# A change to a kernel

A Trainium2 kernel in Tile. Each change is traced through the code before it is run; then its result is given, and at the end why.

## The inputs

From the reference program:

~~~python
D_MODEL = 2048
BATCH = 1
SEQ = 256
DEPTH = 2
HEAD_DIM = 128
BRANCH_HEADS = 4
BRANCH_WIDTH = BRANCH_HEADS * HEAD_DIM
N_BRANCH = 4
A_KV_HEADS = 2
A_HALF_WINDOW = 128
B_WIN_ROWS = 8
B_WIN_COLS = 16
C_PATTERNS = ((128, 1), (512, 4), (2048, 16))
C_GROUPS = len(C_PATTERNS)
C_KV_HEADS = BRANCH_HEADS
D_KV_HEADS = 2
GRID_W = 64
ROPE_THETA = 10000.0
Q_BLOCK = 128
NORM_EPS = 1e-6
F32 = jnp.float32
IN_SPLITS = (
    BRANCH_WIDTH, A_KV_HEADS * HEAD_DIM, A_KV_HEADS * HEAD_DIM, BRANCH_WIDTH,
    BRANCH_WIDTH, BRANCH_WIDTH, BRANCH_WIDTH, BRANCH_WIDTH,
    C_GROUPS * BRANCH_WIDTH, C_KV_HEADS * HEAD_DIM, C_KV_HEADS * HEAD_DIM, BRANCH_WIDTH,
    BRANCH_WIDTH, D_KV_HEADS * HEAD_DIM, D_KV_HEADS * HEAD_DIM, BRANCH_WIDTH,
    N_BRANCH * D_MODEL,
)
IN_WIDTH = sum(IN_SPLITS)
IN_OFFSETS = tuple(int(o) for o in np.cumsum(IN_SPLITS)[:-1])
kernel_name = 'hybrid_gated_four_mixer_encoder'
_drawn_inputs = setup_inputs
def setup_inputs(seed: int = 0) -> dict:
    key = jax.random.key(seed)
    ks = jax.random.split(key, 11)
    nrm = jax.random.normal
    return {
        'x': nrm(ks[0], (BATCH, SEQ, D_MODEL), F32),
        'norm_g': 1.0 + 0.02 * nrm(ks[1], (DEPTH, D_MODEL), F32),
        'w_in': nrm(ks[2], (DEPTH, D_MODEL, IN_WIDTH), F32) * D_MODEL ** -0.5,
        'gate_b': 0.1 * nrm(ks[3], (DEPTH, N_BRANCH, D_MODEL), F32),
        'a_sink': 0.5 * nrm(ks[4], (DEPTH, BRANCH_HEADS), F32),
        'b_rpb': 0.1 * nrm(ks[5], (DEPTH, BRANCH_HEADS, 2 * B_WIN_ROWS - 1, 2 * B_WIN_COLS - 1), F32),
        'd_q_norm': 1.0 + 0.02 * nrm(ks[6], (DEPTH, HEAD_DIM), F32),
        'd_k_norm': 1.0 + 0.02 * nrm(ks[7], (DEPTH, HEAD_DIM), F32),
        'w_branch': nrm(ks[8], (DEPTH, N_BRANCH, BRANCH_WIDTH, D_MODEL), F32) * BRANCH_WIDTH ** -0.5,
        'w_out': nrm(ks[9], (DEPTH, D_MODEL, D_MODEL), F32) * D_MODEL ** -0.5,
        'final_norm_g': 1.0 + 0.02 * nrm(ks[10], (D_MODEL,), F32),
    }
def setup_inputs(seed=0):
    import zlib
    import numpy as np
    out = dict(_drawn_inputs(seed))
    spreads = {}
    factors = {'norm_g': 8.0,
     'gate_b': 8.0,
     'a_sink': 8.0,
     'b_rpb': 6.749,
     'd_q_norm': 8.0,
     'd_k_norm': 8.0,
     'final_norm_g': 2.865}
    for name, (base, spread) in spreads.items():
        noise = np.random.default_rng([zlib.crc32(name.encode()), seed]).standard_normal(out[name].shape)
        drawn = base * np.exp(spread * noise) if base else spread * noise
        out[name] = __import__('jax').numpy.asarray(drawn.astype(out[name].dtype))
    for name, factor in factors.items():
        out[name] = (out[name] * factor).astype(out[name].dtype)
    return out
~~~

## The kernel

This version passes the check below.

~~~python
from contextlib import ExitStack
import numpy as np
import concourse.bass as bass
import concourse.tile as tile
from concourse import mybir
from concourse._compat import with_exitstack
F32 = mybir.dt.float32
F32R = mybir.dt.float32r
BF16 = mybir.dt.bfloat16
AF = mybir.ActivationFunctionType
ALU = mybir.AluOpType
AX = mybir.AxisListType
PSUM = bass.MemoryType.PSUM
P = 128
SEQ = 256
D = 2048
KT = D // P
DEPTH = 2
HD = 128
GRID_W = 64
ROWS = SEQ // GRID_W
EPS = 1e-6
SCALE = HD ** -0.5
NEG = -1e30
NSUB = 640
OFF = {"aq": 0, "ak": 512, "av": 768, "az": 1024, "bq": 1536, "bk": 2048, "bv": 2560, "bz": 3072,
       "cq": 3584, "ck": 5120, "cv": 5632, "cz": 6144, "dq": 6656, "dk": 7168, "dv": 7424, "dz": 7680,
       "g": 8192}
BR = "ABCD"
TOK = (np.arange(SEQ) % 64) * 4 + np.arange(SEQ) // 64
DPERM = np.r_[0:32, 64:96, 32:64, 96:128]
def unit_list(layer):
    u = []
    def proj(*names):
        u.extend(("M", n, 0) for n in names)
    def gates(x):
        for n in range(4):
            u.append(("G", x, n))
            u.append(("R", x, n))
    proj("ck", "cv", "cq0", "cq1", "cq2", "cz")
    proj("akdk", "avdv", "aq", "az")
    gates("C")
    proj("dq", "dz")
    gates("A")
    proj("bk", "bv", "bq", "bz")
    gates("D")
    gates("B")
    for n in range(4):
        u.append(("P", "o", n))
    return u
def unit_subs(kind):
    return 2 if kind == "R" else 8
def sub_list(layer):
    subs = [(ui, si) for ui, (kind, _, _) in enumerate(unit_list(layer)) for si in range(unit_subs(kind))]
    if layer == 0:
        subs.remove((1, 0))
        subs.insert(1, (1, 0))
    return subs
@with_exitstack
def encoder_kernel(ctx: ExitStack, tc: tile.TileContext, a: dict, out: bass.AP):
    nc = tc.nc
    LD = 4
    LS = 2
    NBUSY = 8
    const = ctx.enter_context(tc.tile_pool(name="const", bufs=1))
    per = ctx.enter_context(tc.tile_pool(name="per", bufs=1))
    stp = ctx.enter_context(tc.tile_pool(name="stp", bufs=13))
    wpool = ctx.enter_context(tc.tile_pool(name="wpool", bufs=4))
    wk = ctx.enter_context(tc.tile_pool(name="wk", bufs=2))
    sm = ctx.enter_context(tc.tile_pool(name="sm", bufs=3))
    ps_main = ctx.enter_context(tc.tile_pool(name="ps_main", bufs=2, space=PSUM))
    ps_sc = ctx.enter_context(tc.tile_pool(name="ps_sc", bufs=2, space=PSUM))
    ps_tp = ctx.enter_context(tc.tile_pool(name="ps_tp", bufs=2, space=PSUM))
    uid = [0]
    def nm(s):
        uid[0] += 1
        return f"{s}_{uid[0]}"
    def st(dt=F32):
        return stp.tile([P, 4, SEQ], dt, tag="st", name=nm("st"))
    def f32(ap):
        return ap.bitcast(F32)
    raw_q = {}
    wstate = {}
    def dma_w(j):
        if j < NSUB:
            t = wpool.tile([P, 1024], F32, tag="raw", name=nm("raw"))
            nc.sync.dma_start(t, a["w"][j])
            raw_q[j] = t
    def split_w(j):
        if j < NSUB:
            raw = raw_q.pop(j)
            hi = wpool.tile([P, 1024], F32R, tag="whi", name=nm("whi"), bufs=3)
            lo = wpool.tile([P, 1024], F32R, tag="wlo", name=nm("wlo"), bufs=3)
            for c in (slice(0, 512), slice(512, 1024)) if j == 0 else (slice(0, 1024),):
                halves(raw[:, c], hi[:, c], lo[:, c])
            wstate[j] = (hi, lo)
    NV = DEPTH * (KT + 4)
    x0 = st().rearrange("p a b -> p (a b)")[:, 0:NV + 2 * SEQ]
    vec = const.tile([P, NV], F32, name="vec")
    xT = {0: x0[:, NV:].rearrange("p (k t) -> p k t", k=2)}
    xm = [per.tile([P, 2, 512], F32, name=f"xm{n}") for n in range(4)]
    def dma_x(i):
        if 0 < i < 8:
            xT[i] = st()[:, 0:2, :]
            nc.sync.dma_start(xT[i], a["x"][:, 2 * i:2 * i + 2, :])
    nc.sync.dma_start(x0, a["x0"])
    raw_q[0] = wpool.tile([P, 1024], F32, tag="raw", name=nm("raw"))
    for q in range(2):
        c = slice(q * 512, (q + 1) * 512)
        nc.sync.dma_start(raw_q[0][:, c], a["w"][0][:, c])
    dma_w(1)
    for j in range(2, LD):
        dma_x(j - 1)
        dma_w(j)
    ones = const.tile([P, P], F32, name="ones")
    nc.vector.memset(ones, 1.0)
    warm = const.tile([P, 1], F32, name="warm")
    zero = const.tile([P, 1], F32, name="zero")
    def sqrt_table(col):
        nc.scalar.activation(warm, col, AF.Sqrt)
        nc.vector.tensor_scalar(zero, warm, -1.0, None, ALU.is_lt)
    sqrt_table(ones[:, 0:1])
    busy = ps_sc.tile([P, 512], F32, tag="sc", name=nm("busy"))
    for i in range(NBUSY):
        nc.tensor.matmul(busy[:, 0:P], ones, ones, start=True, stop=True)
    nc.vector.tensor_copy(vec, x0[:, 0:NV])
    g_sb = vec[:, 0:DEPTH * KT].rearrange("p (l k) -> p l k", l=DEPTH)
    sink = vec[:, DEPTH * KT:].rearrange("p (l h) -> p l h", l=DEPTH)
    nsink = const.tile([P, DEPTH, 4], F32, name="nsink")
    nc.vector.tensor_scalar(nsink, sink, -1.0, None, ALU.mult)
    tab = const.tile([P, 640], F32, name="tab")
    ident = tab[:, 0:128]
    cos1, sin1 = (tab[:, c:c + 256].rearrange("p (b d) -> p b d", b=2) for c in (128, 384))
    msk = const.tile([P, 1664], BF16, name="msk")
    cmask = msk[:, 0:1024].rearrange("p (b m) -> p b m", b=2)
    amask = msk[:, 1024:1536].rearrange("p (b m) -> p b m", b=2)
    bmask = msk[:, 1536:1664].rearrange("p (b m) -> p b m", b=2)
    def squares(ss, n, blk):
        s = wk.tile([P, 512], F32, tag="t2", name=nm("sq"))
        nc.scalar.activation(s, xm[n][:, blk, :], AF.Square, accum_out=ss[:, blk, n:n + 1])
        return s
    def rsqrt(v, n, tag):
        s = sm.tile([P, n], F32, tag="rs" + tag, name=nm("rs"))
        y = sm.tile([P, n], F32, tag="ry" + tag, name=nm("ry"))
        nc.scalar.activation(s, v, AF.Sqrt, bias=zero)
        nc.vector.reciprocal(y, s)
        nc.vector.scalar_tensor_tensor(s, y, -0.5, y, op0=ALU.mult, op1=ALU.mult)
        nc.vector.tensor_tensor(s, s, v, op=ALU.mult)
        nc.vector.scalar_tensor_tensor(y, s, 1.5, y, op0=ALU.add, op1=ALU.mult)
        return y
    hs = {}
    def h_tile(n):
        hs[n] = per.tile([P, 2, 4, SEQ], F32R, tag=f"h{n}", name=nm("h"))
        return hs[n]
    def h_split(layer, kt, x):
        t = hs[kt // 4][:, :, kt % 4, :]
        g = g_sb[:, layer, kt:kt + 1] if layer else x0[:, kt:kt + 1]
        halves(x, t[:, 0, :], t[:, 1, :], g)
    def mm3(o, ah, al, bh, bl, start, stop):
        nc.tensor.matmul(o, ah, bh, start=start, stop=False)
        nc.tensor.matmul(o, ah, bl, start=False, stop=False)
        nc.tensor.matmul(o, al, bh, start=False, stop=stop)
    def mm_m(outs, hi, lo, sh, sl, kt0, nk, lo_last=False):
        h3 = hi.rearrange("p (k m) -> p k m", k=2)
        l3 = lo.rearrange("p (k m) -> p k m", k=2)
        for k in range(2 if lo_last else 0):
            kt = kt0 + k
            for a, b in ((sh, h3), (sl, h3), (sh, l3)):
                for blk, o in outs:
                    nc.tensor.matmul(o, a(kt)[:, blk * P:(blk + 1) * P], b[:, k, :],
                                     start=kt == 0 and a is sh and b is h3, stop=kt == nk - 1 and b is l3)
        for k in range(0 if lo_last else 2):
            kt = kt0 + k
            for blk, o in outs:
                s = slice(blk * P, (blk + 1) * P)
                mm3(o, sh(kt)[:, s], sl(kt)[:, s], h3[:, k, :], l3[:, k, :], kt == 0, kt == nk - 1)
    S = {}
    def layer_stats(layer, ss):
        t = sm.tile([P, 2, 2], F32, tag="ssp", name=nm("ssp"))
        v = sm.tile([P, 2], F32, tag="ssv", name=nm("ssv"))
        nc.vector.tensor_tensor(t, ss[:, :, 0:2], ss[:, :, 2:4], op=ALU.add)
        nc.vector.tensor_tensor(v, t[:, :, 0], t[:, :, 1], op=ALU.add)
        nc.vector.tensor_scalar(v, v, 1.0 / D, EPS, ALU.mult, ALU.add)
        S["rc"] = rsqrt(v, 2, "x")
        ev = sm.tile([P, 2], F32, tag="ev", name=nm("ev"))
        nc.vector.tensor_scalar(ev, v, EPS, None, ALU.mult)
        S["ev"] = ev
        S["rcq"] = sm.tile([P, 2], F32, tag="rcq", name=nm("rcq"))
        nc.vector.tensor_scalar(S["rcq"], S["rc"], SCALE, None, ALU.mult)
    def d_tables(layer, w):
        t = wk.tile([P, 2, 2, 2, HD], F32, tag="u", name=nm("dx"), bufs=1)
        nc.sync.dma_start(t[:, 0].rearrange("p t b d -> p (t b d)"), a["tabx"])
        g = t[:, 1, 0, 0, :]
        nc.sync.dma_start(g, a["dn"][layer, w].partition_broadcast(P))
        o = sm.tile([P, 2, 2, HD], F32, tag="dt", name=nm("dt"), bufs=1)
        for i, c, c2, n in ((0, 0, 0, HD), (1, 0, 64, 64), (1, 64, 0, 64)):
            nc.vector.tensor_tensor(o[:, i, :, c:c + n], t[:, 0, i, :, c:c + n],
                                    g[:, c2:c2 + n].unsqueeze(1).to_broadcast([P, 2, n]), op=ALU.mult)
        S["dt"] = o[:, 0], o[:, 1]
    def rope(ps, dst, blk, cos, sin, scale=None):
        n = ps.shape[-1]
        t = wk.tile([P, 512], F32, tag="t1", name=nm("t1"), bufs=1)[:, 0:n]
        u, o, t3 = (y.rearrange("p (h d) -> p h d", d=HD) for y in (ps, dst, t))
        def mul(out, x, tb, c, w):
            y = tb[:, blk, c:c + w].unsqueeze(1).to_broadcast([P, n // HD, w])
            if scale is None:
                nc.vector.tensor_tensor(out, x, y, op=ALU.mult)
            else:
                nc.vector.scalar_tensor_tensor(out, x, scale, y, op0=ALU.mult, op1=ALU.mult)
        mul(o, u, cos, 0, HD)
        for c in (0, 64):
            mul(t3[:, :, c:c + 64], u[:, :, 64 - c:128 - c], sin, c, 64)
        nc.vector.tensor_tensor(dst, dst, t, op=ALU.add)
    def halves(u, hi, lo, scale=None):
        if scale is None:
            nc.scalar.activation(hi, u, AF.Copy)
            nc.vector.tensor_tensor(lo, u, f32(hi), op=ALU.subtract)
        else:
            nc.scalar.activation(hi, u, AF.Copy, scale=scale)
            nc.vector.scalar_tensor_tensor(lo, u, scale, f32(hi), op0=ALU.mult, op1=ALU.subtract)
    def ev_v(ps, key):
        S[key] = [vview(st(F32R)), vview(st(F32R))]
        for blk in range(2):
            hi, lo = (t[:, blk, :] for t in S[key])
            halves(ps[:, blk, :], hi, lo, S["rc"][:, blk:blk + 1])
    def vview(t):
        return t.rearrange("p a b -> p (a b)").rearrange("p (k m) -> p k m", k=2)
    def turn(u, dst, post, done=None):
        x = u.rearrange("p b (h d) -> p h b d", d=HD)
        y = dst.rearrange("p h (b t) -> p h b t", b=2)
        def f(c):
            for a in range(0, P, 32):
                nc.vector.transpose(y[c:c + 32, :, :, a:a + 32], x[a:a + 32, :, :, c:c + 32])
            if c == 96 and done:
                done()
        post.extend(lambda c=c: f(c) for c in range(0, P, 32))
    def ev_M(layer, name, ps, post):
        rc = [S["rcq" if name[1] == "q" and name[0] != "d" else "rc"][:, blk:blk + 1] for blk in range(2)]
        x, kind = name[0].upper(), name[1]
        if kind == "v":
            ev_v(ps, {"avdv": "avdv", "bv": "Bv", "cv": "Cv"}[name])
            if x == "B":
                b_mask()
            return
        u = wk.tile([P, 2, 512], F32, tag="u", name=nm("u"), bufs=1)
        key = x + name[1:]
        for blk in range(2):
            p, o = ps[:, blk, :], u[:, blk, :]
            if kind == "z":
                s = wk.tile([P, 512], F32, tag="t2", name=nm("zs"))
                nc.scalar.activation(s, p, AF.Sigmoid, scale=rc[blk])
                nc.vector.scalar_tensor_tensor(o, p, rc[blk], s, op0=ALU.mult, op1=ALU.mult)
            elif x == "B":
                nc.scalar.activation(o, p, AF.Copy, scale=rc[blk])
            elif x == "C" or name == "aq":
                rope(p, o, blk, cos1, sin1, rc[blk])
            elif name == "akdk":
                rope(p[:, 0:256], o[:, 0:256], blk, cos1, sin1, rc[blk])
                d_squares(p[:, 256:512], 4, blk)
                if blk == 0:
                    S["dku"] = per.tile([P, 2, 256], F32, tag="dku", name=nm("dku"))
                rope(p[:, 256:512], S["dku"][:, blk, :], blk, *S["dt"])
            else:
                d_squares(p, 0, blk)
                rope(p, o, blk, *S["dt"])
        if name == "akdk":
            k_pair("A", u[:, :, 0:256], post)
        elif x == "C" or kind == "z":
            S[key] = st()
            turn(u, S[key], post)
        else:
            S[key + "h"], S[key + "l"] = st(F32R), st(F32R)
            if x == "D":
                d_norms()
                k_pair("D", S["dku"], post)
            turn_split(u, S[key + "h"], S[key + "l"], post)
    def turned(n=4):
        return wk.tile([P, 4, SEQ], F32, tag="T", name=nm("T"), bufs=1)[:, 0:n, :]
    def turn_split(u, hi, lo, post):
        t = turned(hi.shape[1])
        turn(u, t, post, lambda: halves(t, hi, lo))
    def k_pair(x, u, post):
        t = st(F32R)
        S[x + "kh"], S[x + "kl"] = t[:, 0:2, :], t[:, 2:4, :]
        turn_split(u, S[x + "kh"], S[x + "kl"], post)
    def d_squares(p, c, blk):
        n = p.shape[-1] // HD
        if c == 4 and blk == 0:
            S["dv"] = sm.tile([P, 2, 6], F32, tag="dv", name=nm("dv"))
        s = wk.tile([P, 512], F32, tag="t2", name=nm("dsq"))[:, 0:n * HD]
        nc.scalar.activation(s, p, AF.Square)
        nc.vector.tensor_reduce(S["dv"][:, blk, c:c + n], s.rearrange("p (h d) -> p h d", d=HD), axis=AX.X, op=ALU.add)
    def d_norms():
        dv = S["dv"]
        for blk in range(2):
            nc.vector.tensor_scalar(dv[:, blk, :], dv[:, blk, :], 1.0 / HD, S["ev"][:, blk:blk + 1], ALU.mult, ALU.add)
        f = rsqrt(dv.rearrange("p b h -> p (b h)"), 12, "d").rearrange("p (b h) -> p b h", b=2)
        fq = sm.tile([P, 2, 4], F32, tag="fq", name=nm("fq"))
        nc.vector.tensor_scalar(fq, f[:, :, 0:4], SCALE, None, ALU.mult)
        S["fq"] = fq
        for blk in range(2):
            for h in range(2):
                k = S["dku"][:, blk, h * HD:(h + 1) * HD]
                nc.vector.tensor_scalar(k, k, f[:, blk, 4 + h:5 + h], None, ALU.mult)
    def head_v(x, h):
        if x == "A":
            return S["avdv"], (h // 2) * HD
        if x == "D":
            return S["avdv"], 256 + (h // 2) * HD
        return S[x + "v"], h * HD
    def attn_slots(x, layer):
        items = [(h, blk) for h in range(4) for blk in range(2)]
        I = {}
        H = {}
        def s1(t):
            h, blk = items[t]
            qs = slice(blk * P, (blk + 1) * P)
            sc = ps_sc.tile([P, 512], F32, tag="sc", name=nm("sc"))
            if x == "C":
                kt = S["Ck"][:, h, :]
                nc.tensor.matmul(sc[:, 0:SEQ], S["Cq0"][:, h, qs], kt, start=True, stop=True)
                nc.tensor.matmul(sc[:, 256:384], S["Cq1"][:, h, qs], kt[:, qs], start=True, stop=True)
                nc.tensor.matmul(sc[:, 384:512], S["Cq2"][:, h, qs], kt[:, qs], start=True, stop=True)
            else:
                kv = h // 2 if x in "AD" else h
                mm3(sc[:, 0:SEQ], S[x + "qh"][:, h, qs], S[x + "ql"][:, h, qs], S[x + "kh"][:, kv, :],
                    S[x + "kl"][:, kv, :], True, True)
            I[t] = {"sc": sc}
        def s2(t):
            h, blk = items[t]
            it = I[t]
            n = 512 if x == "C" else SEQ
            sc = it["sc"]
            mx = sm.tile([P, 1], F32, tag="mx", name=nm("mx"))
            ng = sm.tile([P, 1], F32, tag="ng", name=nm("ng"))
            den = sm.tile([P, 1], F32, tag="den", name=nm("den"))
            p = wk.tile([P, 512], F32, tag="p", name=nm("p"), bufs=3)
            if x == "D":
                f = S["fq"][:, blk, h:h + 1]
                nc.vector.tensor_reduce(mx, sc[:, 0:n], axis=AX.X, op=ALU.max)
                nc.vector.tensor_scalar(ng, mx, -1.0, f, ALU.mult, ALU.mult)
                nc.scalar.activation(p[:, 0:n], sc[:, 0:n], AF.Exp, bias=ng, scale=f, accum_out=den)
            else:
                if x == "A":
                    m = amask[:, blk, :]
                elif x == "C":
                    m = cmask[:, blk, :]
                else:
                    m = S[f"bias{blk}"][:, h, :]
                if x == "B":
                    nc.vector.tensor_tensor_reduce(
                        out=p[:, 0:n].rearrange("p (j m) -> p j m", j=4), in0=sc[:, 0:n].rearrange("p (j m) -> p j m", j=4),
                        in1=m.rearrange("p (m j) -> p j m", j=4), op0=ALU.add, op1=ALU.max, scale=1.0, scalar=-3e38,
                        accum_out=mx)
                else:
                    nc.vector.tensor_tensor_reduce(out=p[:, 0:n], in0=sc[:, 0:n], in1=m, op0=ALU.add, op1=ALU.max,
                                                   scale=1.0, scalar=-3e38, accum_out=mx)
                if x == "A":
                    nc.vector.tensor_scalar(ng, mx, -1.0, nsink[:, layer, h:h + 1], ALU.mult, ALU.min)
                else:
                    nc.vector.tensor_scalar(ng, mx, -1.0, None, ALU.mult)
                nc.scalar.activation(p[:, 0:n], p[:, 0:n], AF.Exp, bias=ng, scale=1.0, accum_out=den)
            if x == "A":
                es = sm.tile([P, 1], F32, tag="es", name=nm("es"))
                nc.scalar.activation(es, sink[:, layer, h:h + 1], AF.Exp, bias=ng, scale=1.0)
                it["es"] = es
            it["p"], it["den"] = p, den
        def s3(t):
            h, blk = items[t]
            it = I[t]
            p, den = it["p"], it["den"]
            if x == "A":
                nc.vector.tensor_tensor(den, den, it["es"], op=ALU.add)
            if x == "C":
                own = p[:, blk * P:(blk + 1) * P]
                nc.vector.tensor_tensor(p[:, 256:384], p[:, 256:384], p[:, 384:512], op=ALU.add)
                nc.vector.tensor_tensor(own, own, p[:, 256:384], op=ALU.add)
            rd = sm.tile([P, 1], F32, tag="rd", name=nm("rd"))
            nc.vector.reciprocal(rd, den)
            nc.vector.tensor_scalar(p[:, 0:SEQ], p[:, 0:SEQ], rd, None, ALU.mult)
        def s4(t):
            h, blk = items[t]
            it = I.pop(t)
            if blk == 0:
                H[h] = ps_tp.tile([P, 2, SEQ], F32, tag="tp", name=nm("tp"))
            for k in range(2):
                nc.tensor.transpose(H[h][:, k, blk * P:(blk + 1) * P], it["p"][:, k * P:(k + 1) * P], ident)
        def s5(h):
            hi = wk.tile([P, 2, SEQ], F32R, tag="pth", name=nm("pth"))
            lo = wk.tile([P, 2, SEQ], F32R, tag="ptl", name=nm("ptl"))
            halves(H.pop(h), hi, lo)
            H[h] = hi, lo
        def s6(h):
            (vh, vl), vo = head_v(x, h)
            vs = slice(vo, vo + HD)
            y = ps_tp.tile([P, SEQ], F32, tag="tp", name=nm("y"))
            ph, pl = H.pop(h)
            for k in range(2):
                mm3(y, vh[:, k, vs], vl[:, k, vs], ph[:, k, :], pl[:, k, :], k == 0, k == 1)
            H[h] = y
        def s7(h):
            if h == 0:
                S[x + "yh"] = st(F32R)
                S[x + "yl"] = st(F32R)
            yz = wk.tile([P, SEQ], F32, tag="yz", name=nm("yz"), bufs=1)
            nc.vector.tensor_tensor(yz, H.pop(h), S[x + "z"][:, h, :], op=ALU.mult)
            halves(yz, S[x + "yh"][:, h, :], S[x + "yl"][:, h, :])
        n = len(items)
        slots = []
        for t in range(n + 7):
            ops = []
            for lag, fn in ((3, s4), (2, s3), (1, s2), (0, s1)):
                if 0 <= t - lag < n:
                    ops.append((fn, t - lag))
            for lag, fn in ((6, s7), (5, s6), (4, s5)):
                i = t - lag
                if 0 <= i < n and items[i][1] == 1:
                    ops.append((fn, items[i][0]))
            slots.append(ops)
        return slots
    def b_bias(layer):
        for blk in range(2):
            t = st()
            S[f"bias{blk}"] = t
            for jl in range(2):
                j = 2 * blk + jl
                for r in range(ROWS):
                    src = bass.AP(a["rpb"].tensor, ((layer * ROWS + r) * GRID_W + j) * 16 * 127 + 63 - j,
                                  [[4 * 16 * 127 - 4, 16], [127, 16], [1, GRID_W]])
                    p0 = jl * 64 + r * 16
                    nc.sync.dma_start(t[p0:p0 + 16].rearrange("p a b -> p (a b)").rearrange("p (a b) -> p a b", a=16), src)
    def b_mask():
        for blk in range(2):
            t = S[f"bias{blk}"].rearrange("p a b -> p (a b)").rearrange("p (a b) -> p a b", a=16)
            nc.vector.tensor_tensor(t, t, bmask[:, blk, :].unsqueeze(1).to_broadcast([P, 16, GRID_W]), op=ALU.add)
    def ev_gate(layer, x, n, ps):
        b = BR.index(x)
        gb = S.pop("gb")
        G = wk.tile([P, 2, 512], F32, tag="G", name=nm("G"), bufs=1)
        for blk in range(2):
            nc.vector.scalar_tensor_tensor(G[:, blk, :], ps[:, blk, :], S["rc"][:, blk:blk + 1], gb,
                                           op0=ALU.mult, op1=ALU.add)
        nc.scalar.activation(G, G, AF.Sigmoid)
        S["G"] = G
    def ev_branch(x, n, ps, post):
        G = S.pop("G")
        if x == "C":
            S[f"m{n}"] = per.tile([P, 2, 512], F32, tag=f"m{n}", name=nm("m"))
        m = S[f"m{n}"]
        for blk in range(2):
            o = m if x == "C" else G
            nc.vector.tensor_tensor(o[:, blk, :], ps[:, blk, :], G[:, blk, :], op=ALU.mult)
        if x != "C":
            nc.vector.tensor_tensor(m, m, G, op=ALU.add)
        if x == "B":
            S[f"mh{n}"], S[f"ml{n}"] = st(F32R), st(F32R)
            turn_split(m, S[f"mh{n}"], S[f"ml{n}"], post)
    def ev_out(n, ps, post):
        nc.vector.tensor_tensor(xm[n], ps, xm[n], op=ALU.add)
        for blk in range(2):
            s = squares(F["ss"], n, blk)
        if n == 0:
            sqrt_table(s[:, 0:1])
        h_tile(n)
        t = turned()
        def split():
            for c in range(4):
                h_split(1, 4 * n + c, t[:, c, :])
        turn(xm[n], t, post, split)
    F = {}
    def new_sums():
        F["ss"] = sm.tile([P, 2, 4], F32, tag="ss", name=nm("ss"))
    def fin_start():
        for h in range(2):
            F[h] = st().rearrange("p a b -> p (a b)")
            nc.sync.dma_start(F[h], a["fg"][0:1, h * 1024:(h + 1) * 1024].partition_broadcast(P))
        F["x"] = {}
    def ev_last(n, blk, ps):
        x = xm[n][:, blk, :]
        ss = F["ss"]
        nc.vector.tensor_tensor(x, ps, x, op=ALU.add)
        s = squares(ss, n, blk)
        if n == 0:
            sqrt_table(s[:, 0:1])
        o = x if n < 3 else wk.tile([P, 512], F32, tag="p", name=nm("xo"), bufs=3)
        nc.vector.scalar_tensor_tensor(o, x, -0.5, F[n // 2][:, (n % 2) * 512:(n % 2 + 1) * 512],
                                       op0=ALU.mult, op1=ALU.mult)
        F["x"][n, blk] = o
        if n == 2:
            t = sm.tile([P, 1], F32, tag=f"sv{blk}", name=nm("sv"), bufs=1)
            F["v", blk] = t
            nc.vector.tensor_tensor(t, ss[:, blk, 0:1], ss[:, blk, 1:2], op=ALU.add)
            nc.vector.tensor_tensor(t, t, ss[:, blk, 2:3], op=ALU.add)
            nc.vector.tensor_scalar(t, t, 1.0 / D, EPS, ALU.mult, ALU.add)
        if n == 3:
            y, v, r = (sm.tile([P, 1], F32, tag=f"f{k}{blk}", name=nm("f"), bufs=1) for k in "yvr")
            nc.scalar.activation(y, ss[:, blk, 3:4], AF.Sqrt, scale=1.0 / D, bias=F["v", blk])
            nc.vector.scalar_tensor_tensor(v, ss[:, blk, 3:4], 1.0 / D, F["v", blk], op0=ALU.mult, op1=ALU.add)
            nc.vector.reciprocal(y, y)
            nc.vector.scalar_tensor_tensor(r, y, v, y, op0=ALU.mult, op1=ALU.mult)
            nc.vector.scalar_tensor_tensor(r, r, -3.0, y, op0=ALU.add, op1=ALU.mult)
            for m in range(4):
                t = F["x"][m, blk]
                if m == 1:
                    nc.scalar.activation(t, t, AF.Copy, scale=r)
                else:
                    nc.vector.tensor_scalar(t, t, r, None, ALU.mult)
                (nc.scalar if m == 1 else nc.sync).dma_start(out[:, blk, m * 512:(m + 1) * 512], t)
    def h_tiles(i):
        if i < 8:
            for c in range(2):
                h_split(0, 2 * i + c, xT[i][:, c, :])
    def dma_xm(n):
        nc.sync.dma_start(xm[n], a["xm"][:, :, n * 512:(n + 1) * 512])
    def first_squares(n):
        for blk in range(2):
            squares(F["ss"], n, blk)
    new_sums()
    for n in range(4):
        h_tile(n)
    h_tiles(0)
    split_w(0)
    split_w(1)
    h_tiles(1)
    early = {3: lambda: nc.sync.dma_start(tab, a["tab"]),
             24: lambda: nc.sync.dma_start(msk, a["msk"]),
             **{4 + n: lambda n=n: dma_xm(n) for n in range(4)},
             **{8 + n: lambda n=n: first_squares(n) for n in range(4)}}
    side = []
    post = []
    late = []
    held = []
    j = 0
    for layer in range(DEPTH):
        final = layer + 1 == DEPTH
        units = unit_list(layer)
        opened = {}
        for ui, si in sub_list(layer):
            kind, name, i = units[ui]
            nsub = unit_subs(kind)
            alone = final and (kind, i) == ("P", 3)
            if si == 0:
                if kind == "G":
                    b = BR.index(name)
                    gb = wk.tile([P, 512], F32, tag="gb", name=nm("gb"), bufs=1)
                    nc.sync.dma_start(gb, a["gate_b"][layer, b:b + 1, i * 512:(i + 1) * 512].partition_broadcast(P))
                    S["gb"] = gb
                if name == "bk":
                    b_bias(layer)
                if (kind, i) == ("P", 0):
                    new_sums()
                    if final:
                        fin_start()
                ps = ps_main.tile([P, 2, 512], F32, tag="main", name=nm("ps"))
                outs = [(blk, ps[:, blk, :]) for blk in range(2)]
                if alone:
                    outs[1] = 1, ps_main.tile([P, 2, 512], F32, tag="main", name=nm("ps"))[:, 1, :]
                if kind == "R":
                    yh, yl = S[name + "yh"], S[name + "yl"]
                    sh, sl = (lambda k: yh[:, k, :]), (lambda k: yl[:, k, :])
                elif kind == "P":
                    sh, sl = (lambda k, h=h: S[f"m{h}{k // 4}"][:, k % 4, :] for h in "hl")
                else:
                    sh, sl = (lambda k, h=h: hs[k // 4][:, h, k % 4, :] for h in range(2))
                opened[ui] = ps, outs, sh, sl
            ps, outs, sh, sl = opened[ui]
            nk = 2 * nsub
            if (name, si) in (("akdk", 5), ("dq", 5)):
                d_tables(layer, int(name == "akdk"))
            dma_x(j + LD - 1)
            dma_w(j + LD)
            h_tiles(j + LS - 1)
            split_w(j + LS)
            if j in early:
                early[j]()
            if j == 11:
                layer_stats(0, F["ss"])
                ev_M(*held.pop())
            hi, lo = wstate.pop(j)
            half = alone and si >= 5
            mm_m(outs[:1] if half else outs, hi, lo, sh, sl, 2 * si, nk, j == 0)
            if half:
                late.append((hi, lo, si))
            for f in post[:1]:
                f()
            del post[:1]
            if si == nsub - 1:
                if kind == "M" and "rc" not in S:
                    held.append((layer, name, ps, post))
                elif kind == "M":
                    ev_M(layer, name, ps, post)
                elif kind == "G":
                    ev_gate(layer, name, i, ps)
                elif kind == "R":
                    ev_branch(name, i, ps, post)
                elif not final:
                    ev_out(i, ps, post)
                    if i == 3:
                        layer_stats(1, F["ss"])
                else:
                    ev_last(i, 0, outs[0][1])
                    for h, l, s in late:
                        mm_m(outs[1:], h, l, sh, sl, 2 * s, nk)
                    ev_last(i, 1, outs[1][1])
                if kind == "M" and name[1:] == "z":
                    x = name[0].upper()
                    for s in attn_slots(x, layer):
                        side.append(s)
                        if x == "C":
                            side.append([])
            if side:
                for fn, arg in side.pop(0):
                    fn(arg)
            j += 1
        assert final or not side
def _tiles(w):
    return w.reshape(-1, 2, P, 512).transpose(0, 2, 1, 3).reshape(-1, P, 1024)
def _columns(name):
    if name in ("akdk", "avdv"):
        parts = [(name[0:2], 0, 256), (name[2:4], 0, 256)]
    elif name[1] == "q" and name[0] == "c":
        parts = [("cq", 512 * int(name[2]), 512)]
    else:
        parts = [(name, 0, 512)]
    cols = []
    for n, o, w in parts:
        c = np.arange(OFF[n] + o, OFF[n] + o + w)
        if n in ("dq", "dk"):
            c = c.reshape(-1, HD)[:, DPERM].reshape(-1)
        cols.append(c)
    return cols
def _weights(w_in, w_branch, w_out):
    out = np.empty((NSUB, P, 1024), w_in.dtype)
    j = 0
    for layer in range(DEPTH):
        wi = w_in[layer]
        tiles = []
        for kind, name, i in unit_list(layer):
            if kind == "M":
                w = np.concatenate([wi[:, c] for c in _columns(name)], 1)
            elif kind == "G":
                o = OFF["g"] + BR.index(name) * D + i * 512
                w = wi[:, o:o + 512]
            elif kind == "R":
                w = w_branch[layer, BR.index(name)][:, i * 512:(i + 1) * 512]
            else:
                w = w_out[layer][:, i * 512:(i + 1) * 512]
            tiles.append(_tiles(w))
        for ui, si in sub_list(layer):
            out[j] = tiles[ui][si]
            j += 1
    assert j == NSUB
    return out
def _cols(v):
    return np.ascontiguousarray(np.moveaxis(v.reshape(*v.shape[:-1], KT, P), -1, 0))
def _constants():
    f = np.float32
    def ang(pos, half):
        inv = np.power(10000.0, -(np.arange(half) / half)).astype(f)
        return pos.astype(f)[:, None] * inv[None, :]
    a1 = ang(TOK, 64)
    ax = np.concatenate([ang(TOK // GRID_W, 32), ang(TOK % GRID_W, 32)], 1)
    c = {}
    for key, an in (("1", a1), ("x", ax)):
        for fn, tb in (("cos", np.tile(np.cos(an), 2)), ("sin", np.concatenate([-np.sin(an), np.sin(an)], 1))):
            c[fn + key] = tb.reshape(2, P, HD).transpose(1, 0, 2).reshape(P, 2 * HD)
    q, k = TOK[:, None], TOK[None, :]
    am = np.where(np.abs(q - k) <= 128, 0.0, NEG)
    g1 = np.where(np.abs(q - k) <= 64, 0.0, NEG)
    g2 = np.where(q % 4 == k % 4, 0.0, NEG)
    g3 = np.where(q % 16 == k % 16, 0.0, NEG)
    cm = np.empty((P, 2, 512))
    bm = np.empty((P, 2, GRID_W))
    col = np.arange(GRID_W)
    for b in range(2):
        s = slice(b * P, (b + 1) * P)
        cm[:, b] = np.concatenate([g1[s], g2[s, s], g3[s, s]], 1)
        start = np.clip(TOK[s] % GRID_W - 8, 0, GRID_W - 16)[:, None]
        bm[:, b] = np.where((col[None] >= start) & (col[None] < start + 16), 0.0, NEG)
    am = am.reshape(2, P, SEQ).transpose(1, 0, 2)
    t = {"tab": [np.eye(P), c["cos1"], c["sin1"]], "tabx": [c["cosx"], c["sinx"]],
         "msk": [cm.reshape(P, -1), am.reshape(P, -1), bm.reshape(P, -1)]}
    dt = {"tab": f, "tabx": f, "msk": mybir.dt.np(BF16)}
    return {n: np.ascontiguousarray(np.concatenate(v, 1).astype(dt[n])) for n, v in t.items()}
def _layout(x, norm_g, w_in, gate_b, a_sink, b_rpb, d_q_norm, d_k_norm, w_branch, w_out, final_norm_g):
    arr = {"w": _weights(w_in, w_branch, w_out)}
    arr["x"] = _cols(x[0][TOK]).transpose(0, 2, 1)
    arr["gate_b"] = gate_b
    arr["fg"] = final_norm_g.reshape(1, D)
    arr["x0"] = np.concatenate([_cols(norm_g).reshape(P, -1), np.broadcast_to(a_sink.reshape(1, -1), (P, DEPTH * 4)),
                                arr["x"][:, 0:2].reshape(P, -1)], 1)
    arr["xm"] = x[0][TOK].reshape(2, P, D).transpose(1, 0, 2)
    arr["dn"] = np.stack([d_q_norm[:, DPERM], d_k_norm[:, DPERM]], 1)[:, :, None]
    pad = np.pad(b_rpb, ((0, 0), (0, 0), (0, 0), (48, 48)), mode="edge")
    rows = np.stack([pad[:, :, 7 - r:11 - r] for r in range(ROWS)], 1)
    arr["rpb"] = np.broadcast_to(rows.reshape(DEPTH, ROWS, 1, 16, 127), (DEPTH, ROWS, GRID_W, 16, 127))
    arr = {n: np.ascontiguousarray(v) for n, v in arr.items()}
    arr.update(_constants())
    return arr
def kernel(**inputs):
    import concourse.bacc as bacc
    from concourse.bass_utils import run_bass_kernel_spmd
    arrays = _layout(**{n: np.asarray(v) for n, v in inputs.items()})
    nc = bacc.Bacc("TRN2", target_bir_lowering=False, num_devices=1)
    a = {n: nc.dram_tensor(n, v.shape, mybir.dt.from_np(v.dtype), kind="ExternalInput").ap()
         for n, v in arrays.items()}
    o = nc.dram_tensor("out", (P, 2, D), F32, kind="ExternalOutput").ap()
    with tile.TileContext(nc) as tc:
        encoder_kernel(tc, a, o)
    r = run_bass_kernel_spmd(nc, [arrays], core_ids=[0])
    res = r.results[0]["out"]
    y = np.empty((1, SEQ, D), res.dtype)
    y[0, TOK] = res.transpose(1, 0, 2).reshape(SEQ, D)
    return y
~~~

## The check

Each version is built for the chip and then run in the instruction-level simulator with its race detector on. The run must end, and the outputs must be finite and agree with the reference within bounds. A version can fail by a data race, a semaphore race, a deadlock, NaN or inf, wrong values, a read of memory that it has not written, or a refusal by the build. The simulator fills memory that was never written with NaN and refuses most reads of bytes that still belong to an earlier tile. Tile gives a tile its slot at its first write; tiles of one tag take their slots in the order in which the code first writes them, while other ready work may be reordered; a deadlock over slots is found when the kernel is built. The race detector takes semaphore waits and drains, with what follows from them, as order. Queue order serves between TensorE's matmuls and transposes, except in the row-tile case below; on another engine it does not order a compute instruction's write after an earlier compute instruction's read, whatever the distance. It also counts as data races, when nothing orders them, two engines on one PSUM bank and 32-partition quadrant, reads included; two matmuls from different row tiles of one tiling mode into one bank and quadrant; and two Pool instructions in which different Q7 cores both read or both write the same 16 partitions, the cores being counted from each operand's start partition. A wait on an engine's compute instruction covers its earlier compute instructions. Most reads of SBUF or PSUM bytes last written under another tensor's name are refused, padding included.

## Change 1, to the kernel above

~~~diff
--- before.py
+++ after.py
@@ -61,7 +61,7 @@
     nc = tc.nc
     LD = 4
     LS = 2
-    NBUSY = 8
+    NBUSY = 10
     const = ctx.enter_context(tc.tile_pool(name="const", bufs=1))
     per = ctx.enter_context(tc.tile_pool(name="per", bufs=1))
     stp = ctx.enter_context(tc.tile_pool(name="stp", bufs=13))
@@ -81,9 +81,13 @@
         return ap.bitcast(F32)
     raw_q = {}
     wstate = {}
-    def dma_w(j):
+    def hold(t, after):
+        if after is not None:
+            nc.gpsimd.tensor_copy(t[:, 0:1], after)
+    def dma_w(j, after=None):
         if j < NSUB:
             t = wpool.tile([P, 1024], F32, tag="raw", name=nm("raw"))
+            hold(t, after)
             nc.sync.dma_start(t, a["w"][j])
             raw_q[j] = t
     def split_w(j):
@@ -92,26 +96,31 @@
             hi = wpool.tile([P, 1024], F32R, tag="whi", name=nm("whi"), bufs=3)
             lo = wpool.tile([P, 1024], F32R, tag="wlo", name=nm("wlo"), bufs=3)
             for c in (slice(0, 512), slice(512, 1024)) if j == 0 else (slice(0, 1024),):
-                halves(raw[:, c], hi[:, c], lo[:, c])
+                last = halves(raw[:, c], hi[:, c], lo[:, c])
             wstate[j] = (hi, lo)
+            return last
+        return None
     NV = DEPTH * (KT + 4)
     x0 = st().rearrange("p a b -> p (a b)")[:, 0:NV + 2 * SEQ]
     vec = const.tile([P, NV], F32, name="vec")
     xT = {0: x0[:, NV:].rearrange("p (k t) -> p k t", k=2)}
     xm = [per.tile([P, 2, 512], F32, name=f"xm{n}") for n in range(4)]
-    def dma_x(i):
+    def dma_x(i, after=None):
         if 0 < i < 8:
             xT[i] = st()[:, 0:2, :]
+            hold(xT[i][:, 0, :], after)
             nc.sync.dma_start(xT[i], a["x"][:, 2 * i:2 * i + 2, :])
     nc.sync.dma_start(x0, a["x0"])
     raw_q[0] = wpool.tile([P, 1024], F32, tag="raw", name=nm("raw"))
     for q in range(2):
         c = slice(q * 512, (q + 1) * 512)
         nc.sync.dma_start(raw_q[0][:, c], a["w"][0][:, c])
-    dma_w(1)
-    for j in range(2, LD):
-        dma_x(j - 1)
-        dma_w(j)
+    dma_w(1, x0[:, 0:1])
+    dma_x(1, raw_q[0][:, 0:1])
+    dma_w(2, raw_q[0][:, 512:513])
+    dma_x(2, raw_q[1][:, 0:1])
+    dma_w(3, xT[1][:, 0, 0:1])
+    assert LD == 4
     ones = const.tile([P, P], F32, name="ones")
     nc.vector.memset(ones, 1.0)
     warm = const.tile([P, 1], F32, name="warm")
@@ -213,11 +222,10 @@
         nc.vector.tensor_tensor(dst, dst, t, op=ALU.add)
     def halves(u, hi, lo, scale=None):
         if scale is None:
-            nc.scalar.activation(hi, u, AF.Copy)
-            nc.vector.tensor_tensor(lo, u, f32(hi), op=ALU.subtract)
-        else:
-            nc.scalar.activation(hi, u, AF.Copy, scale=scale)
-            nc.vector.scalar_tensor_tensor(lo, u, scale, f32(hi), op0=ALU.mult, op1=ALU.subtract)
+            return (nc.scalar.activation(hi, u, AF.Copy),
+                    nc.vector.tensor_tensor(lo, u, f32(hi), op=ALU.subtract))
+        return (nc.scalar.activation(hi, u, AF.Copy, scale=scale),
+                nc.vector.scalar_tensor_tensor(lo, u, scale, f32(hi), op0=ALU.mult, op1=ALU.subtract))
     def ev_v(ps, key):
         S[key] = [vview(st(F32R)), vview(st(F32R))]
         for blk in range(2):
@@ -225,15 +233,27 @@
             halves(ps[:, blk, :], hi, lo, S["rc"][:, blk:blk + 1])
     def vview(t):
         return t.rearrange("p a b -> p (a b)").rearrange("p (k m) -> p k m", k=2)
-    def turn(u, dst, post, done=None):
-        x = u.rearrange("p b (h d) -> p h b d", d=HD)
+    def turn(u, dst, post, done=None, step=3):
+        n = u.shape[-1]
+        t = wk.tile([P, 2, 512], F32, tag="T", name=nm("T"), bufs=1)[:, :, 0:n]
+        x = t.rearrange("p b (h d) -> p h b d", d=HD)
         y = dst.rearrange("p h (b t) -> p h b t", b=2)
-        def f(c):
-            for a in range(0, P, 32):
-                nc.vector.transpose(y[c:c + 32, :, :, a:a + 32], x[a:a + 32, :, :, c:c + 32])
-            if c == 96 and done:
+        moves = [(c, a) for c in range(0, P, 32) for a in range(0, P, 32)]
+        def f(k):
+            if k == 0:
+                nc.vector.transpose(t, u)
+            for c, a in moves[k * step:(k + 1) * step]:
+                nc.scalar.activation(y[c:c + 32, :, :, a:a + 32], x[a:a + 32, :, :, c:c + 32], AF.Copy)
+            if (k + 1) * step >= len(moves) and done:
                 done()
-        post.extend(lambda c=c: f(c) for c in range(0, P, 32))
+        post.extend(lambda k=k: f(k) for k in range(-(-len(moves) // step)))
+    def turn_split(u, tmp, hi, lo, post, step=3):
+        t = tmp.rearrange("p (h t) -> p h t", t=SEQ)
+        turn(u, t, post, lambda: halves(t, hi, lo), step)
+    def k_pair(x, u, tmp, post):
+        t = st(F32R)
+        S[x + "kh"], S[x + "kl"] = t[:, 0:2, :], t[:, 2:4, :]
+        turn_split(u, tmp, S[x + "kh"], S[x + "kl"], post)
     def ev_M(layer, name, ps, post):
         rc = [S["rcq" if name[1] == "q" and name[0] != "d" else "rc"][:, blk:blk + 1] for blk in range(2)]
         x, kind = name[0].upper(), name[1]
@@ -264,7 +284,7 @@
                 d_squares(p, 0, blk)
                 rope(p, o, blk, *S["dt"])
         if name == "akdk":
-            k_pair("A", u[:, :, 0:256], post)
+            k_pair("A", u[:, :, 0:256], u[:, 0, :], post)
         elif x == "C" or kind == "z":
             S[key] = st()
             turn(u, S[key], post)
@@ -272,17 +292,10 @@
             S[key + "h"], S[key + "l"] = st(F32R), st(F32R)
             if x == "D":
                 d_norms()
-                k_pair("D", S["dku"], post)
-            turn_split(u, S[key + "h"], S[key + "l"], post)
+                k_pair("D", S["dku"], S["dku"].rearrange("p b m -> p (b m)"), post)
+            turn_split(u, u.rearrange("p b m -> p (b m)"), S[key + "h"], S[key + "l"], post)
     def turned(n=4):
         return wk.tile([P, 4, SEQ], F32, tag="T", name=nm("T"), bufs=1)[:, 0:n, :]
-    def turn_split(u, hi, lo, post):
-        t = turned(hi.shape[1])
-        turn(u, t, post, lambda: halves(t, hi, lo))
-    def k_pair(x, u, post):
-        t = st(F32R)
-        S[x + "kh"], S[x + "kl"] = t[:, 0:2, :], t[:, 2:4, :]
-        turn_split(u, S[x + "kh"], S[x + "kl"], post)
     def d_squares(p, c, blk):
         n = p.shape[-1] // HD
         if c == 4 and blk == 0:
@@ -454,7 +467,7 @@
             nc.vector.tensor_tensor(m, m, G, op=ALU.add)
         if x == "B":
             S[f"mh{n}"], S[f"ml{n}"] = st(F32R), st(F32R)
-            turn_split(m, S[f"mh{n}"], S[f"ml{n}"], post)
+            turn_split(m, m.rearrange("p b m -> p (b m)"), S[f"mh{n}"], S[f"ml{n}"], post, 6)
     def ev_out(n, ps, post):
         nc.vector.tensor_tensor(xm[n], ps, xm[n], op=ALU.add)
         for blk in range(2):
@@ -462,11 +475,11 @@
         if n == 0:
             sqrt_table(s[:, 0:1])
         h_tile(n)
-        t = turned()
+        t = wk.tile([P, 4, SEQ], F32, tag="u", name=nm("u"), bufs=1)
         def split():
             for c in range(4):
                 h_split(1, 4 * n + c, t[:, c, :])
-        turn(xm[n], t, post, split)
+        turn(xm[n], t, post, split, 6)
     F = {}
     def new_sums():
         F["ss"] = sm.tile([P, 2, 4], F32, tag="ss", name=nm("ss"))
@@ -511,6 +524,7 @@
             for c in range(2):
                 h_split(0, 2 * i + c, xT[i][:, c, :])
     def dma_xm(n):
+        hold(xm[n][:, 0, :], xT[min(n + 5, 7)][:, 0, 0:1])
         nc.sync.dma_start(xm[n], a["xm"][:, :, n * 512:(n + 1) * 512])
     def first_squares(n):
         for blk in range(2):
@@ -521,9 +535,11 @@
     h_tiles(0)
     split_w(0)
     split_w(1)
-    h_tiles(1)
-    early = {3: lambda: nc.sync.dma_start(tab, a["tab"]),
-             24: lambda: nc.sync.dma_start(msk, a["msk"]),
+    def dma_const(t, name, after):
+        hold(t, after)
+        nc.sync.dma_start(t, a[name])
+    early = {3: lambda: dma_const(tab, "tab", xT[4][:, 0, 0:1]),
+             24: lambda: dma_const(msk, "msk", xm[3][:, 0, 0:1]),
              **{4 + n: lambda n=n: dma_xm(n) for n in range(4)},
              **{8 + n: lambda n=n: first_squares(n) for n in range(4)}}
     side = []
@@ -543,6 +559,8 @@
                 if kind == "G":
                     b = BR.index(name)
                     gb = wk.tile([P, 512], F32, tag="gb", name=nm("gb"), bufs=1)
+                    if (layer, name, i) == (0, "C", 0):
+                        hold(gb, xm[3][:, 0, 0:1])
                     nc.sync.dma_start(gb, a["gate_b"][layer, b:b + 1, i * 512:(i + 1) * 512].partition_broadcast(P))
                     S["gb"] = gb
                 if name == "bk":
@@ -570,7 +588,7 @@
             dma_x(j + LD - 1)
             dma_w(j + LD)
             h_tiles(j + LS - 1)
-            split_w(j + LS)
+            behind = split_w(j + LS)
             if j in early:
                 early[j]()
             if j == 11:
@@ -578,39 +596,41 @@
                 ev_M(*held.pop())
             hi, lo = wstate.pop(j)
             half = alone and si >= 5
-            mm_m(outs[:1] if half else outs, hi, lo, sh, sl, 2 * si, nk, j == 0)
+            mm_m(outs[:1] if half else outs, hi, lo, sh, sl, 2 * si, nk, j < 4)
             if half:
                 late.append((hi, lo, si))
-            for f in post[:1]:
-                f()
-            del post[:1]
-            if si == nsub - 1:
-                if kind == "M" and "rc" not in S:
-                    held.append((layer, name, ps, post))
-                elif kind == "M":
-                    ev_M(layer, name, ps, post)
-                elif kind == "G":
-                    ev_gate(layer, name, i, ps)
-                elif kind == "R":
-                    ev_branch(name, i, ps, post)
-                elif not final:
-                    ev_out(i, ps, post)
-                    if i == 3:
-                        layer_stats(1, F["ss"])
-                else:
-                    ev_last(i, 0, outs[0][1])
-                    for h, l, s in late:
-                        mm_m(outs[1:], h, l, sh, sl, 2 * s, nk)
-                    ev_last(i, 1, outs[1][1])
-                if kind == "M" and name[1:] == "z":
-                    x = name[0].upper()
-                    for s in attn_slots(x, layer):
-                        side.append(s)
-                        if x == "C":
+            with ExitStack() as order:
+                for ins in behind or ():
+                    order.enter_context(tc.issue_after(ins.ins))
+                for f in post[:1]:
+                    f()
+                del post[:1]
+                if si == nsub - 1:
+                    if kind == "M" and "rc" not in S:
+                        held.append((layer, name, ps, post))
+                    elif kind == "M":
+                        ev_M(layer, name, ps, post)
+                    elif kind == "G":
+                        ev_gate(layer, name, i, ps)
+                    elif kind == "R":
+                        ev_branch(name, i, ps, post)
+                    elif not final:
+                        ev_out(i, ps, post)
+                        if i == 3:
+                            layer_stats(1, F["ss"])
+                    else:
+                        ev_last(i, 0, outs[0][1])
+                        for h, l, s in late:
+                            mm_m(outs[1:], h, l, sh, sl, 2 * s, nk)
+                        ev_last(i, 1, outs[1][1])
+                    if kind == "M" and name[1:] == "z":
+                        x = name[0].upper()
+                        for s in attn_slots(x, layer):
+                            side.append(s)
                             side.append([])
-            if side:
-                for fn, arg in side.pop(0):
-                    fn(arg)
+                if side:
+                    for fn, arg in side.pop(0):
+                        fn(arg)
             j += 1
         assert final or not side
 def _tiles(w):
~~~

### Trace

1. Hunks in order.
 - `NBUSY` becomes 10: more matmuls into `busy`.
 - `hold` puts a Pool `tensor_copy` into column 0 of a tile ahead of its DMA: tags `raw`, `st`, `gb`, and `xm`, `tab`, `msk`.
 - `split_w` returns the `halves` pair.
 - The opening loads are written out by hand.
 - `turn` makes one VectorE transpose into tag `T`, then 16 ScalarE block copies, `step` per post.
 - `turn_split` and `k_pair` take `tmp`: `u`, `dku` or `m` itself.
 - `ev_out` stages in tag `u`.
 - The bare `h_tiles(1)` goes.
 - `mm_m` uses its reordered loop for `j < 4`.
 - The tail runs under `issue_after`.
 - Every attention slot is followed by `[]`.

2. Opening loads. `dma_w(1, x0[:, 0:1])` copies x0, whose DMA is already written in the code. `dma_x(1, raw_q[0][:, 0:1])` reads the first half of raw 0, and `dma_w(2, ...512:513)` the second. raw 1 and `xT[1]` exist before `dma_x(2)` and `dma_w(3)`. Both copy and DMA write the new tile, an overlap for which Tile generates the semaphore. Pool touches only SBUF, and each core reads and writes its own partitions. Sound.

3. Later holds. At j=3, `xT[4]` was loaded by `dma_x(4)` at j=1. At j=4+n, `xT[min(n+5,7)]` was loaded at j=n+2 (n=3: `xT[7]` at j=4). msk at 24 and the first gb read `xm[3]`, loaded at j=7. All have writers.

4. Does removing `h_tiles(1)` leave h tiles 2 and 3 unwritten? At j=0 the loop calls `h_tiles(j + LS - 1)` = `h_tiles(1)`. The matmuls reading kt=2 come at j=2. Closed.

5. `j < 4` in `mm_m`. j=0 and j=1 open units 0 and 1 at kt=0, and `start=kt == 0 and a is sh and b is h3` fires once per half, each half being its own bank. j=2 and j=3 continue with start False. No group is cleared midway.

6. Arithmetic of `turn`. The block transpose gives t[a+i, b, 128h+c+j] = u[a+j, b, 128h+c+i]. The copy to `y[c:c+32, :, :, a:a+32]` sets y[c+i, h, b, a+j] to that value, which is the desired transpose. With `tmp` equal to `u`, the first post moves all of `u` to `T` before any copy overwrites it. Shapes: `u` flattened gives 4x256; `u[:, 0, :]` and `dku` give 2x256. Values are right once all posts have run.

7. Number of posts. `-(-16 // 3)` = 6 where there were 4; with step 6 it is 3. The loop runs `post[:1]`, one per sub. Most projection units have 8 subs, so a queue of 6 drains in the next one: cq2's in cz, aq's in az, bq's in bz. `ev_out(3)` queues 3, finished at si=2 of the next layer's first unit, while `hs[3]` is first read at si=6. In time. `d_tables` at akdk si=5 takes tag `u` with cz's sixth post outstanding, but that post reads only `T`.

8. Unit dq. Its `ev_M` calls `k_pair("D", ...)` and then `turn_split(u, ...)`: 6+6 = 12 posts, formerly 4+4 = 8. The queue beforehand: az's 6 drained in the first C gate unit, and `ev_branch` for C adds none, so it is empty. dq's posts therefore start at dz si=0. Posts 1 to 6 finish `Dkh`/`Dkl` at si=5. Post 7 (si=6) transposes `u`, and post 8 (si=7) makes three more copies. Posts 9 to 12 remain, and only post 12 calls `halves(t, hi, lo)`, which writes `S["Dqh"]` and `S["Dql"]`.

9. When is `Dqh` first read? At dz si=7 the D slots are appended and `side.pop(0)` runs in that same iteration, if nothing is queued ahead. C's 30 entries start at cz si=7 and 32 subs follow up to az's end, so they are gone. A's 30 entries start at az si=7, and `gates("C")` alone has 4*(8+2) = 40 subs. `side` is empty. Slot 0 is `s1(0)`: `mm3(sc[:, 0:SEQ], S["Dqh"][:, h, qs], S["Dql"]..., S["Dkh"]...)`.

10. Thus the code emits matmuls on `Dqh` and `Dql` at dz si=7, while their only writer is emitted four subs later, at si=3 of gate unit A0. Slot 1 follows two subs after slot 0, also before it. Could Tile turn this around? Dependencies follow access history in code order, so the later `halves` is a write after a read, not the producer of the read. `issue_after` only adds edges to the `split_w` instructions. Nothing supplies these bytes. In the old code post 8 ran at si=7 before `side.pop(0)`, so the new step count opens the gap.

11. Tag `u`, bufs=1, at dz si=7: `ev_M(dz)` first writes a new `u` while posts 9 to 12 still access the old one. Would that be a cycle? Those posts need `T`, the old `u` and the `st` tiles, none of which waits on dz's `u`. PSUM has a second `main` slot for the next unit. Other ready work may pass, so no cycle is shown; a residual risk.

12. Doubled slots elsewhere: D's 30 entries fit before `gates("D")`, and B's fit in the 40 subs of `gates("D")` before `gates("B")`. `assert final or not side` holds. The return type behind `ins.ins` is not printed.

13. Ranking. The read of `Dqh`/`Dql` before any write is certain on every schedule, already in layer 0. The slot overlap on `u` is only possible trouble. The forecast is a refused read of memory never written or still owned by an earlier `st` tile; a build-time cycle from the unplaced tile is the lesser alternative.

Verdict before the run: it reads memory that it has not written, or goes out of bounds (chance of passing: 4 in 100).

### Result

The version read memory that it had not written, or went out of bounds.

~~~text
RuntimeError: Attempt to read data for sbuf tensor st_660_3316 (id: 624) accessed memory that's potentially conflicting with
  - st_93_548 (line 79, id: 106)
~~~

## Trying a fix

Steps 8 to 10 found it. `st_660_3316` is likely `Dqh` or `Dql`, read before `halves` writes it, over bytes last held by `st_93_548`, from `st` at line 79. The repair needs at most 8 posts queued by `dq`, as 4+4.

~~~diff
--- before.py
+++ after.py
@@ -254,5 +254,5 @@
         t = st(F32R)
         S[x + "kh"], S[x + "kl"] = t[:, 0:2, :], t[:, 2:4, :]
-        turn_split(u, tmp, S[x + "kh"], S[x + "kl"], post)
+        turn_split(u, tmp, S[x + "kh"], S[x + "kl"], post, 4 if x == "D" else 3)
     def ev_M(layer, name, ps, post):
         rc = [S["rcq" if name[1] == "q" and name[0] != "d" else "rc"][:, blk:blk + 1] for blk in range(2)]
@@ -294,5 +294,5 @@
                 d_norms()
                 k_pair("D", S["dku"], S["dku"].rearrange("p b m -> p (b m)"), post)
-            turn_split(u, u.rearrange("p b m -> p (b m)"), S[key + "h"], S[key + "l"], post)
+            turn_split(u, u.rearrange("p b m -> p (b m)"), S[key + "h"], S[key + "l"], post, 4 if x == "D" else 3)
     def turned(n=4):
         return wk.tile([P, 4, SEQ], F32, tag="T", name=nm("T"), bufs=1)[:, 0:n, :]
~~~

Sixteen block copies at step 4 make four posts per turn. Post 8 runs at `dz` si=7, before `side.pop(0)`, so both halves are written before `s1(0)`, and `ev_M` for `dz` takes its `u` after the last access to the old one. Other six-post queues drain in time. The `st` count peaks at 13 of 13 while B runs beside `Dyh` and `Dyl`, a tight fit; a fault hidden behind the first remains possible. Chance of passing: 85 in 100.

The patched version passed the check.

The run confirms that the refused read is gone; the patched version was not run on a chip. The patch cures the fault and gives up only the spread of three copies per post in the turns that `dq` queues, now four; the turn of `dz` keeps three. The forecast's "peaks at 13 of 13" is false: in code order B reaches 11, and `s1(7)` has read `Bk` and `Bq` for the last time before `s7(0)` writes its pair.

## Why change 1 failed

The rule is from the check: most reads, those of these matmuls included, must find bytes written under that tile's own name, so the code must write them ahead of the read. In the passing kernel, four posts per `turn` gave 4+4 = 8, and the last ran in the sub of the first read, ahead of `side.pop(0)`. A chip would be harmed too: by the code's order the early D scores would come from stale bytes, since the dependency Tile traces makes the late write follow the read.

The trace in hindsight. The forecast of change 1 was right. Steps 8 to 10 hold and decided it. Recounted, 30 slot entries against 40 gate subs and 3 posts at step 6 agree. Step 11's doubt over tag `u` rested on the slot rules; the build gave a program, so no cycle was found, and with 8 posts the old `u` is finished before dz's `ev_M`, so the patched version lacks that overlap. Step 12 left `ins.ins` open on unprinted lines; the build accepted it.

To carry over. When work is split into a different number of deferred pieces drained one per iteration, add up all pieces queued together and compare the iteration of the last one, which does the write, with the iteration of the first read.
